# A change to a kernel

A Trainium2 kernel in raw Bass. Each change is traced through the code before it is run; then its result is given, and at the end why.

## The inputs

From the reference program:

~~~python
D_MODEL = 1024
BATCH = 1
SEQ = 256
DEPTH = 1
GRID_W = 64
CTX_LEN = 256
NORM_EPS = 1e-6
ROPE_BASE = 10000.0
MASK_VALUE = -1e30
DA_HEADS = 4
DA_HEAD_DIM = 64
Q_BLOCK = 128
WA_HEADS = 8
WA_KV_HEADS = 2
WA_GROUP = WA_HEADS // WA_KV_HEADS
WA_HEAD_DIM = 64
WINDOW = 128
BAND_BLOCK = WINDOW
QA_COLS = DA_HEADS * 2 * DA_HEAD_DIM
KA_COLS = DA_HEADS * 2 * DA_HEAD_DIM
VA_COLS = DA_HEADS * 2 * DA_HEAD_DIM
QB_COLS = WA_HEADS * WA_HEAD_DIM
KB_COLS = WA_KV_HEADS * WA_HEAD_DIM
VB_COLS = WA_KV_HEADS * WA_HEAD_DIM
IN_COLS = QA_COLS + KA_COLS + VA_COLS + QB_COLS + KB_COLS + VB_COLS
SPLIT_POINTS = [QA_COLS, QA_COLS + KA_COLS, QA_COLS + KA_COLS + VA_COLS,
                QA_COLS + KA_COLS + VA_COLS + QB_COLS,
                QA_COLS + KA_COLS + VA_COLS + QB_COLS + KB_COLS]
DA_OUT = DA_HEADS * 2 * DA_HEAD_DIM
WA_OUT = WA_HEADS * WA_HEAD_DIM
MIX_WIDTH = DA_OUT + WA_OUT
N_EXPERTS = 32
TOP_K = 4
D_EXPERT = 1024
SWIGLU_LIMIT = 7.0
MOBA_HEADS = 8
def setup_inputs(seed=0):
    out = dict(first_inputs(seed))
    for name, value in second_inputs(seed + 1).items():
        if name != "x":
            out[name + "_2"] = value
    return out
def setup_inputs(seed=0):
    import zlib
    import numpy as np
    out = dict(_drawn_inputs(seed))
    spreads = {}
    factors = {'norm1_g': 2.961,
     'lam_k1': 8.0,
     'lam_q2': 8.0,
     'sink': 64.0,
     'b_router': 3.815,
     'b_gate_up': 8.0,
     'b_down': 22.104,
     'norm_mem_2': 3.091,
     'ffn_conv_b_2': 3.446,
     'subln_g': 3.0,
     'swa_sinks_2': 4.478}
    for name, (base, spread) in spreads.items():
        noise = np.random.default_rng([zlib.crc32(name.encode()), seed]).standard_normal(out[name].shape)
        drawn = base * np.exp(spread * noise) if base else spread * noise
        out[name] = __import__('jax').numpy.asarray(drawn.astype(out[name].dtype))
    for name, factor in factors.items():
        out[name] = (out[name] * factor).astype(out[name].dtype)
    return out
~~~

## The kernel

This version passes the check below. Parts that the changes do not touch are left out, as marked.

~~~python
from contextlib import ExitStack
import numpy as np
import concourse.bass as bass
from concourse import mybir
F32 = mybir.dt.float32
F32R = mybir.dt.float32r
I32 = mybir.dt.int32
U32 = mybir.dt.uint32
ALU = mybir.AluOpType
ACT = mybir.ActivationFunctionType
AX = mybir.AxisListType
P = 128
D = 1024
# ... lines 14 to 52 left out
AT_X = 0
# ... lines 54 to 69 left out
AT_GMB, AT_GSW, AT_GME = 8192, 22272, 4096
AT_MERGED = 10240
AT_FT, AT_UB, AT_GELU, AT_FHI = 4096, 9728, 11776, 13312
# ... lines 73 to 100 left out
def build(nc, io, out):
    ctx = ExitStack()
    with ctx:
        def sb(name, shape, dt=F32):
            return ctx.enter_context(nc.sbuf_tensor(name, shape, dt))
        def sem(name):
            return ctx.enter_context(nc.semaphore(name))
# ... lines 108 to 195 left out
        xg, sgt, s_hot = buf(AT_XG, KC, 2 * SLOTS), buf(AT_SGT, T), buf(AT_S, TT, 2, SLOTS)
        sg_hot, esel = buf(AT_SG, TT, 2 * SLOTS), buf(AT_SEL, SLOTS)
        memT, bias = buf(AT_MEM, KC, T), buf(AT_BIAS, 8, 384)
        b_gu, b_dn = buf(AT_BGU, 2 * D_EXPERT), buf(AT_BDN, D)
        g_e, lin_e, sig_e, u_e, a_e = (buf(x, 512) for x in (AT_G, AT_LIN, AT_SIGM, AT_U, AT_A))
        aT_e, y_e = buf(AT_AT, 4, P), buf(AT_Y, 512)
        sq_m = buf(AT_PT + 1536, 2, T)
        w_scaled, w_shift = buf(AT_KME, KC, N_EXPERTS), buf(AT_KME + 256, KC, N_EXPERTS)
        x_tm, diag = buf(AT_X, TT, D), buf(AT_DIAG, TT, P)
        g2_diag, g2_rows = buf(AT_G2D, KC, P), buf(AT_G2, 512)
        final_row, post_row, last_row = buf(AT_GROW, D), buf(AT_POSTROW, D), buf(AT_LASTROW, D)
        unread_tm = {"mix": buf(AT_S2, D), "post": buf(AT_QMB, D), "last": buf(AT_H, D)}
        step_tm = {"post": buf(AT_GME, TT, D), "last": buf(AT_UB, TT, D)}
        h, k_me, v_me = buf(AT_H, KC, T), buf(AT_KME, 4, T), buf(AT_VME, TT, 512)
        q_mb, k_mb, v_mb = buf(AT_QMB, 4, T), buf(AT_KMB, 4, T), buf(AT_VMB, TT, 512)
        q_sw, k_sw, v_sw = buf(AT_QSW, 4, T), buf(AT_KSW, 2, T), buf(AT_VSW, TT, P)
        q_me = buf(AT_QME, 4, T)
        s_c, e_c = buf(AT_S2, 2, 2, T), buf(AT_E2, 2, 2, T)
        pT_c = [buf(AT_PT2 + 512 * b, 2, 2, P) for b in range(2)]
        oT = [q_mb, q_sw, q_me]
        gate = [buf(AT_GMB, KC, T), buf(AT_GSW, KC, T), buf(AT_GME, KC, T)]
        merged = buf(AT_MERGED, KC, T)
        fT = buf(AT_FT, FC, T)
        x_hi, h_lo = buf(AT_HI, KC, T, of=arena_r), buf(AT_H, KC, T, of=arena_r)
        merged_lo = buf(AT_MERGED, KC, T, of=arena_r)
        f_hi, f_lo = buf(AT_FHI, FC, T, of=arena_r), buf(AT_FT, FC, T, of=arena_r)
        u_gate = [buf(AT_UB + 1024 * b, 2, T) for b in range(2)]
        u_val = [buf(AT_UB + 1024 * b + 512, 2, T) for b in range(2)]
        gelu = buf(AT_GELU, 2, T)
        small_in, x_in, ctx_in, bucket_in = sem("small_in"), sem("x_in"), sem("ctx_in"), sem("bucket_in")
        slot_full = [sem(f"slot_full{i}") for i in range(RING)]
        ada_mm, moe_units = sem("ada_mm"), sem("moe_units")
        mem_in, bgu_in, bdn_in = sem("mem_in"), sem("bgu_in"), sem("bdn_in")
        bias_out, bias_in, sw_bias_in = sem("bias_out"), sem("bias_in"), sem("sw_bias_in")
        dve_chain = sem("dve_chain")
        ones_set, cs_zero, csig_set, cs_set, bgu_zero = (sem("ones_set"), sem("cs_zero"), sem("csig_set"),
                                                         sem("cs_set"), sem("bgu_zero"))
        brow_mm, brow_set = sem("brow_mm"), sem("brow_set")
        sq_set, sq_used = sem("sq_set"), sem("sq_used")
        ms_set, root_set = sem("ms_set"), sem("root_set")
        lam_set, lame_set, subln_set = sem("lam_set"), sem("lame_set"), sem("subln_set")
        ada_row, ada_t, ada_col = sem("ada_row"), sem("ada_t"), sem("ada_col")
        hx_x, hx_c, scaled1 = sem("hx_x"), sem("hx_c"), sem("scaled1")
        proj_mm, proj_dve, proj_act = sem("proj_mm"), sem("proj_dve"), sem("proj_act")
        sc_mm, max_set, exp_set, p_set = sem("sc_mm"), sem("max_set"), sem("exp_set"), sem("p_set")
        sinkexp_set = sem("sinkexp_set")
        pt_mm, pt_set, pv_mm, pv_set = sem("pt_mm"), sem("pt_set"), sem("pv_mm"), sem("pv_set")
        ov_set, osq_set, oms_set, oroot_set, yda_set = (sem("ov_set"), sem("osq_set"), sem("oms_set"),
                                                        sem("oroot_set"), sem("yda_set"))
        out_mm, x1_set = sem("out_mm"), sem("x1_set")
        router_set, consts_mm = sem("router_set"), sem("consts_mm")
        log_mm, log_set, top_set, tope_set, route_set = (sem("log_mm"), sem("log_set"), sem("top_set"),
                                                         sem("tope_set"), sem("route_set"))
        tm_set = sem("tm_set")
        rank_mm, most_set = sem("rank_mm"), sem("most_set")
        gt_mm, gt_set, bdn_set = sem("gt_mm"), sem("gt_set"), sem("bdn_set")
        g2_set, g2_mm, rows_in, x2_mm, z_set = (sem("g2_set"), sem("g2_mm"), sem("rows_in"), sem("x2_mm"),
                                                sem("z_set"))
        sum_set, diag_set, turn_mm, mo_mm = sem("sum_set"), sem("diag_set"), sem("turn_mm"), sem("mo_mm")
        w_hi_set, w_lo_set, part_mm, c_act = sem("w_hi_set"), sem("w_lo_set"), sem("part_mm"), sem("c_act")
        h_hi_set, h_lo_set = sem("h_hi_set"), sem("h_lo_set")
        mg_hi_set, mg_lo_set, f_hi_set, f_lo_set = (sem("mg_hi_set"), sem("mg_lo_set"), sem("f_hi_set"),
                                                    sem("f_lo_set"))
        kv_mm, kv_act, x1_mm, bias_mm = sem("kv_mm"), sem("kv_act"), sem("x1_mm"), sem("bias_mm")
        kvw_in = {"k": sem("keys_in"), "v": sem("values_in")}
# ... lines 261 to 267 stand in the diff
        quarter_in = {(q, i): sem(f"quarter_in{q}{i}") for q in (1, 2) for i in range(3)}
        gather_mm, x_ready, s_ready, sel_ready = sem("gather_mm"), sem("x_ready"), sem("s_ready"), sem("sel_ready")
        sg_ready, h_free, g_ready, sig_ready = sem("sg_ready"), sem("h_free"), sem("g_ready"), sem("sig_ready")
        u_ready, a_ready, at_mm, at_ready = sem("u_ready"), sem("a_ready"), sem("at_mm"), sem("at_ready")
        sgt_mm, sgt_ready, y_ready = sem("sgt_mm"), sem("sgt_ready"), sem("y_ready")
        more_done, shifted = sem("more_done"), sem("shifted")
        more_full = {at: sem(f"more_full{at}") for at in PAIRS}
        def units(stream, plan):
            at, out_ = 0, []
            for _, _, _, n_ in plan:
                out_.append(io[stream][at:at + P * n_].rearrange("(p n) -> p n", p=P))
                at += P * n_
            return out_
        w_gu, w_dn = io["w_gate_up"], io["w_down"]
        first, second, memory = units("first", FIRST), units("second", SECOND), units("memory", MEMORY)
        def unit_dst(index, src):
            return ring[:, index, 0:src.shape[1]]
        WIDE_FROM = U_MOD2 + 2
        WIDE = RING - RING1
        SLOT_1 = [u % RING1 if u < WIDE_FROM else RING1 + u - WIDE_FROM if u < WIDE_FROM + WIDE else (u - WIDE) % RING1
                  for u in range(U_MOE)]
        def filled(u):
            return 16 * SLOT_1[:u + 1].count(SLOT_1[u])
        def fills1(at):
            return SLOT_1.count(at)
        def last_in(at):
            return max(u for u in range(U_MOE) if SLOT_1[u] == at)
        def filled_c(c):
            at = SLOT_C[c % RING2]
            return 16 * (fills1(at) + (N_EXPERTS if at in PAIRS else 0) + c // RING2 + 1)
        JOBS = ([("qa", 0), ("qa", 1)] + [("ka", i) for i in range(4)] + [("va", i) for i in range(4)]
                + [("qb", 0), ("qb", 1), ("kb", 0), ("vb", 0), ("vt", 0)])
        ROPED = [i for i, (n, _) in enumerate(JOBS) if n[0] in "qk"]
        COPIED = [i for i, (n, _) in enumerate(JOBS) if n[0] in "kv"]
        EARLY = 10
        MEM_JOB = 4
        BIAS_JOB = 2
        COL_BANKS = (6, 4, 3, 2)
        ROW_BANKS = (5, 7)
        PARTS1 = [(U_IN + u, 512, m) for u in range(4) for m in range(4)] + [(U_IN + 4, 2 * P, m) for m in range(2)]
        N_PARTS1 = len(PARTS1)
        JOB_PARTS = ([(0, 1), (2, 3)] + [(4 + i,) for i in range(4)] + [(8 + i // 2 * 2, 9 + i // 2 * 2) for i in range(4)]
                     + [(12, 13), (14, 15), (16,), (17,), ()])
        LAST_JOB = [max(n for n, parts in enumerate(JOB_PARTS) if p in parts) for p in range(N_PARTS1)]
        def part1(p, of):
            u, width, m = PARTS1[p]
            return of[:, SLOT_1[u], 0:KC * width].rearrange("p (k n) -> p k n", k=KC)[:, :, P * m:P * m + P]
        def split_after(n):
            free = [p for p in range(HI_PARTS, N_PARTS1) if LAST_JOB[p - HI_PARTS] == n]
            return free
        def upto(jobs, n):
            return sum(j <= n for j in jobs)
        N_DA, N_AT = 8, 16
        def step_a(a):
            return (a // 4, a % 4) if a < N_DA else ((a - N_DA) % 2, (a - N_DA) // 2)
        def p_upto(a):
            return a + 1 if a < N_DA else N_DA + 2 * (a - N_DA + 1)
        TURNS = []
        for a in range(N_AT + 2):
            if 1 <= a <= N_AT:
                TURNS.append(("p", a - 1, 0))
                if a - 1 >= N_DA:
                    TURNS.append(("p", a - 1, 1))
        TURNS += [("y", 0, 0), ("y", 1, 0)]
        def turn(kind, a, c=0):
# ... lines 333 to 381 left out
        def chain(engine, done):
            count = [0]
            def link(ins):
                count[0] += 1
                ins.then_inc(done, 1)
                engine.wait_ge(done, count[0])
# ... lines 388 to 396 left out
        def _(sp):
            def load(u, dst, src):
# ... lines 399 to 403 left out
                sp.dma_start(dst, src).then_inc(slot_full[at], 16)
# ... lines 405 to 425 left out
                pair_of(0, w_gu[N_EXPERTS - 1, 1], slot_full)
                for q, e in ((1, N_EXPERTS - 2), (2, N_EXPERTS - 1)):
                    sp.wait_ge(moe_units, (N_EXPERTS - 1) * UNITS_EXPERT - 2 + q)
                    whole = ring[:, PAIRS[q]:PAIRS[q] + 2, :].rearrange("p a n -> p (a n)")
                    for i in range(4):
                        at = slice(SLOT // 2 * i, SLOT // 2 * i + SLOT // 2)
                        sp.dma_start(whole[:, at], w_dn[e][:, at]).then_inc(
                            quarter_in[q, i] if i < 3 else slot_full[PAIRS[q]], 16)
            sp.dma_start(xT, io["xT"]).then_inc(x_in, 16)
            sp.dma_start(hx[:, :, T:2 * T], io["ctxT"]).then_inc(ctx_in, 16)
            for u, src in enumerate(first):
                if u == U_IN + 4:
                    sp.dma_start(memT, io["memT"]).then_inc(mem_in, 16)
                load(u, unit_dst(SLOT_1[u], src), src)
                if u == U_OUT:
                    for at in (PAIRS[0], PAIRS[0] + 1):
                        sp.wait_ge(*freed[last_in(at)])
                    pair_of(0, w_gu[0, 0], slot_full)
            for q, src in ((1, w_gu[0, 1]), (2, w_gu[1, 0])):
                for at in (PAIRS[q], PAIRS[q] + 1):
                    sp.wait_ge(*freed[last_in(at)])
                pair_of(q, src, slot_full)
            sp.wait_ge(x1_mm, TT)
            for i in range(3):
                load_memory(i)
            sp.wait_ge(most_set, 1)
            count = sp.value_load(most_i[0:1, 0:1], min_val=0, max_val=T)
            sp.wait_ge(bias_mm, 1)
            sp.dma_start(final_row, io["rows"][:, 0, :]).then_inc(rows_in, 16)
            stream()
            with sp.If(count > SLOTS):
                with sp.Fori(1, ROUNDS_MORE + 1) as r:
                    with sp.Fori(0, N_EXPERTS) as e:
                        for q, src in ((0, w_gu[e, 0]), (1, w_gu[e, 1]), (2, w_dn[e])):
                            sp.wait_ge(moe_units, (r * N_EXPERTS + e) * UNITS_EXPERT + (q - 2))
                            pair_of(q, src, more_full)
                sp.wait_ge(moe_units, (ROUNDS_MORE + 1) * N_EXPERTS * UNITS_EXPERT)
            for c, src in enumerate(second):
                at = SLOT_C[c % RING2]
                if c < RING2:
                    sp.wait_ge(moe_units, UNITS_EXPERT * (N_EXPERTS - 1) + 1 + PAIRS.index(at // 2 * 2))
                else:
                    sp.wait_ge(*freed_c[c - RING2])
                sp.dma_start(unit_dst(at, src), src).then_inc(slot_full[at], 16)
            for t in range(TT):
                for half in range(2):
                    sp.wait_ge(o_set, 2 * t + half + 1)
                    at = slice(512 * half, 512 * half + 512)
                    sp.dma_start(out[:, t, at], x_tm[:, t, at]).then_inc(o_out, 16)
            sp.wait_ge(o_out, 16 * 2 * TT)
        def bias_loads(engine, group, landed):
            for qt in range(TT):
                keys, at = P * (qt + 1), P * qt
                for quad in range(4):
                    q_last = P * qt + 32 * quad + 31
                    src = bass.AP(bias_rows, 512 * 8 * group + T - 1 - q_last, [[1, 32], [512, 8], [1, keys]])
                    engine.dma_start(bias[32 * quad:32 * quad + 32, :, at:at + keys], src).then_inc(landed, 16)
        BIAS_LOADS = 4 * TT
        @block.gpsimd
        def _(pool):
            nc.gpsimd.memset(eps[:, 0:1], EPS).then_inc(ones_set, 1)
            nc.gpsimd.memset(eps[:, 1:2], 4 * EPS).then_inc(ones_set, 1)
            nc.gpsimd.memset(ones[:], 1.0).then_inc(ones_set, 1)
            nc.gpsimd.memset(cs, 0.0).then_inc(cs_zero, 1)
            pool.wait_ge(pv_mm, N_AT)
# ... lines 491 to 496 stand in the diff
                return nc.tensor.matmul(out_, lhsT, rhs, start=start, stop=stop, **kw)
            def sum_squares(norm, src, bank, width, k0=0, k1=KC):
                for k in range(k0, k1):
                    pe.wait_ge(sq_set, KC * norm + k + 1)
                    mm(ps[:, bank, 0:width], ones[:], src[:, k % 2, :], k == 0, k == KC - 1).then_inc(sq_used, 1)
            def keep_warm(bank, count):
                for _ in range(count):
                    mm(ps[:, bank, 0:T], ident, cos, True, True)
            pe.wait_ge(ones_set, 3)
            sum_squares(NORM1, sq, 7, 2 * T)
            def ada_rows(n, bank):
                u = n if n < 4 else U_MOD2 + n - 4
                w = slot(SLOT_1[u], KC)
                pe.wait_ge(slot_full[SLOT_1[u]], filled(u))
                if n:
                    pe.wait_ge(ada_row, n)
                for k in range(KC):
                    for j in range(4):
                        last = mm(ps[32 * j:32 * j + 32, bank, 0:P], cs[:, k, :], w[:, k, P * j:P * j + P],
                                  k == 0, k == KC - 1)
                last.then_inc(ada_mm, 1)
            def ada_turn(n, bank):
                pe.wait_ge(ada_row, n + 1)
                if n > 4:
                    pe.wait_ge(ada_col, n)
                nc.tensor.transpose(ps[:, bank, 0:P], modrow[:, n % 2, :], ident).then_inc(ada_t, 1)
            pe.wait_ge(cs_set, 1)
            for n in range(4):
                ada_rows(n, 5)
                ada_turn(n, COL_BANKS[n])
            keep_warm(0, 6)
            def split_product(o, hi, lo, x_hi_, x_lo_, first, last):
                mm(o, hi, x_hi_, first, False, skip_group_check=True)
                mm(o, hi, x_lo_, False, False, skip_group_check=True)
                return mm(o, lo, x_hi_, False, last, skip_group_check=True)
            def project(n):
                name, i = JOBS[n]
                if n >= 2:
                    pe.wait_ge(proj_dve, upto(ROPED, n - 2))
                    if upto(COPIED, n - 2):
                        pe.wait_ge(proj_act, upto(COPIED, n - 2))
                bank = ps[:, n % 2, :]
                if name == "vt":
                    pe.wait_ge(proj_act, upto(COPIED, n - 1))
                    for t in range(4):
                        last = nc.tensor.transpose(bank[:, P * t:P * t + P], vb_t[:, P * t:P * t + P], ident)
                    last.then_inc(proj_mm, 1)
                    return
                if name == "va":
                    p = JOB_PARTS[n][0]
                    pe.wait_ge(w_lo_set, p + 2)
                    u, _, m = PARTS1[p]
                    w_hi = w_high[:, p % HI_PARTS:p % HI_PARTS + 2].rearrange("p c k n -> p k c n")
                    w_lo = ring_r[:, SLOT_1[u], :].rearrange("p (k n) -> p k n", k=KC)[:, :, P * m:P * m + 2 * P]
                    for c in range(2):
                        t = 2 * (i % 2) + c
                        tok = slice(P * t, P * t + P)
                        for k in range(KC):
                            last = split_product(bank[:, T * c:T * c + T], hx_hi[:, k, tok], hx_lo[:, k, tok], w_hi[:, k],
                                                 w_lo[:, k], k == 0, k == KC - 1)
                else:
                    wide = T if name[0] == "q" else 2 * T
                    for c, p in enumerate(JOB_PARTS[n]):
                        w_hi, w_lo = part_hi(p), part1(p, ring_r)
                        pe.wait_ge(w_lo_set, p + 1)
# ... lines 562 to 882 left out
            for k in range(KC):
                if k >= 4:
                    pe.wait_ge(h_lo_set, 2 * KC + k - 3)
                for t in range(TT):
                    last = turned(x_tm, t, k)
# ... lines 888 to 1026 left out
            for t in range(TT):
                pe.wait_ge(diag_set, TT + t + 1)
                for k in range(KC):
                    if t and k >= 4:
                        pe.wait_ge(h_lo_set, 3 * KC + k - 3)
                    last = turned(x_tm, t, k)
# ... lines 1033 to 1056 left out
        def _(act):
# ... lines 1058 to 1065 left out
            def square(norm, k, dst, src, scale=1.0):
                if k >= 2:
                    act.wait_ge(sq_used, KC * norm + k - 1)
                A(dst, src, ACT.Square, scale=scale).then_inc(sq_set, 1)
# ... lines 1070 to 1159 left out
            def copy_memory(n):
                act.wait_ge(kv_mm, n + 1)
                kind, i, part_ = chunk(n)
                dst = k_me[:, n] if kind == "k" else v_me[:, part_, T * (i - 2):T * (i - 2) + T]
                A(dst, ps[:, 2, 0:T], ACT.Copy).then_inc(kv_act, 1)
# ... lines 1165 to 1290 left out
            def copy_c(n):
# ... lines 1292 to 1298 left out
                if name == "kvsw":
# ... lines 1300 to 1302 left out
                    dst, src = v_sw, ps[:, bank_c(n), T:2 * T].rearrange("p (a b) -> p a b", a=2)
                elif name == "vmb":
                    dst, src = v_mb[:, :, T * i:T * i + T], pair
                else:
                    to = {"qmb": q_mb, "kmb": k_mb, "qsw": q_sw, "qme": q_me}[name]
                    dst, src = to[:, 2 * i:2 * i + 2], pair
                A(dst, src, ACT.Copy).then_inc(c_act, 1)
            def square_tm(stage, n, src, total, scale=1.0):
                if n:
                    act.wait_ge(sum_set, n)
                A(unread_tm[stage].rearrange("p (a b) -> p a b", a=2), src, ACT.Square, scale=scale,
# ... lines 1314 to 1325 left out
                square_tm("mix", t, banks_tm(4 + 2 * t), sums_mix[:, 1, t:t + 1])
            for t in range(TT):
                act.wait_ge(z_set, t + 1)
                square_tm("mix", TT + t, halves(x_tm[:, t]), sums_mix[:, 0, t:t + 1])
            act.wait_ge(ms_set, 1)
            A(roots_mix[:], roots_mix[:], ACT.Sqrt).then_inc(root_set, 1)
            load_table(ACT.Exp)
            split_hi_part(HI_PARTS - 1)
            for k in range(KC):
                turned_hi(k, col("mix_pre"), 0)
            for n in range(C_EARLY):
                copy_c(n)
                if n + 2 <= C_EARLY:
                    split_hi(n + 2)
            def copy_turn_c(s):
                kind, j, qt, keys, heads = step_c(s)
                nk = keys // P
                act.wait_ge(c_pt, s + 1)
                if s >= 2:
                    act.wait_ge(c_pv, s - 1)
                A(pT_c[s % 2][:, 0:heads, 0:nk, :], ps[:, 2, 0:P * heads * nk].rearrange("p (a b c) -> p a b c", a=heads, b=nk),
                  ACT.Copy).then_inc(c_pts, 1)
            for a in range(N_C + 2):
                if a < N_C:
                    kind, j, qt, keys, heads = step_c(a)
                    b = a % 2
                    act.wait_ge(c_max, a + 1)
                    if a >= 2:
                        act.wait_ge(c_pt, a - 1)
                    for c in range(heads):
                        src = s_c[:, b, c, 0:keys] if kind < 2 else ps[:, 4 + 2 * b, 0:keys]
                        A(e_c[:, b, c, 0:keys], src, ACT.Exp, bias=negm[:, b, c:c + 1],
                          scale=MEM_SCALE if kind == 2 else 1.0, accum_out=esum[:, b, c:c + 1]).then_inc(c_exp, 1)
                    if kind == 1:
                        for c in range(heads):
                            A(esink[:, b, c:c + 1], col("swa_sink")[:, 2 * j + c:2 * j + c + 1], ACT.Exp,
                              bias=negm[:, b, c:c + 1]).then_inc(c_sink, 1)
                if c_filler(a) is not None:
                    split_hi(c_filler(a) + 1)
                    copy_c(c_filler(a))
                if 1 <= a <= N_C:
                    copy_turn_c(a - 1)
                if a >= 2:
                    kind, j, qt, keys, heads = step_c(a - 2)
                    act.wait_ge(c_pv, a - 1)
                    A(oT[kind][:, j, P * qt:P * qt + P], ps[:, 3, 0:P], ACT.Copy).then_inc(c_pvs, 1)
            load_table(ACT.Sqrt)
            act.dma_start(post_row, io["rows"][:, 1, :]).then_inc(rows_in, 16)
            act.dma_start(last_row, io["rows"][:, 2, :]).then_inc(rows_in, 16)
            split_hi(J_OUT + 1)
            for i in range(4):
                act.wait_ge(mg_set, 4 + i + 1)
                A(x_hi[:, 2 * i:2 * i + 2], merged[:, 2 * i:2 * i + 2], ACT.Copy).then_inc(mg_hi_set, 1)
            def root_tm(done, sums, roots, t, twice=0):
                act.wait_ge(sum_set, done)
                A(roots[:, t:t + 1], sums[:, t:t + 1], ACT.Sqrt, bias=eps[:, twice:twice + 1],
                  scale=(4.0 if twice else 1.0) / D).then_inc(root_set, 1)
            for n in range(2, 5):
                split_hi(J_OUT + n)
            for t in range(TT):
                if t:
                    act.wait_ge(part_mm, 2 * J_OUT + KC)
                else:
                    act.wait_ge(mo_mm, 1)
                square_tm("post", 2 * TT + t, banks_tm(4 + 2 * t), sums_post[:, t:t + 1], scale=0.5)
                root_tm(2 * TT + t + 1, sums_post, roots_post, t, twice=1)
            split_hi_part(2 * J_UP + 2)
            for t in range(TT):
                act.wait_ge(x3_set, t + 1)
                square_tm("post", 3 * TT + t, halves(x_tm[:, t]), sums_ffn[:, t:t + 1])
                root_tm(3 * TT + t + 1, sums_ffn, roots_ffn, t)
            load_table(ACT.Gelu_apprx_tanh)
            split_hi_part(2 * J_UP + 3)
            for k in range(KC):
                turned_hi(k, col("ffn_pre"), KC)
            def hidden_hi(n):
                act.wait_ge(f_set, n + 1)
                A(f_hi[:, 2 * n:2 * n + 2], fT[:, 2 * n:2 * n + 2], ACT.Copy).then_inc(f_hi_set, 1)
            for n in range(FC // 2):
                if n >= 2:
                    act.wait_ge(f_set, n - 1)
                for two in range(2):
                    act.wait_ge(part_mm, done(J_UP + 2 * n + two))
                    for c in range(2):
                        ch = FC * two + 2 * n + c
                        A((u_gate, u_val)[two][n % 2][:, c], ps[:, UP_BANK + 2 * (n % 2) + two, T * c:T * c + T], ACT.Identity,
                          bias=col("conv_b")[:, ch:ch + 1],
                          scale=col("conv_w")[:, 88 + ch:89 + ch]).then_inc(tap2_set, 1)
                    split_hi(J_UP + 2 * n + two + 2)
                act.wait_ge(conv_set, 2 * n + 1)
                if n >= 1:
                    act.wait_ge(f_set, n)
                A(gelu, u_gate[n % 2], ACT.Gelu_apprx_tanh).then_inc(gelu_set, 1)
                if n >= 1:
                    hidden_hi(n - 1)
            hidden_hi(FC // 2 - 1)
            for j in range(J_DN + 2, N_JOBS):
                split_hi(j)
            load_table(ACT.Sqrt)
            for t in range(TT):
                act.wait_ge(y_mm, t + 1)
                square_tm("last", 4 * TT + t, banks_tm(2 * t), sums_last[:, t:t + 1])
                root_tm(4 * TT + t + 1, sums_last, roots_last, t)
        @block.vector
        def _(dve):
            V = nc.vector
            link = chain(dve, dve_chain)
            dve.wait_ge(small_in, 16)
            lam4 = col("lam").rearrange("p (a b d) -> p a b d", a=2, b=2)
            link(V.tensor_tensor(lamw[:], lam4[:, :, 0], lam4[:, :, 1], ALU.mult))
            V.tensor_reduce(lamv[:, 0:2], lamw[:], AX.X, ALU.add).then_inc(lam_set, 1)
            dve.wait_ge(csig_set, 1)
            dve.wait_ge(cs_zero, 1)
            cvec = col("cvec").rearrange("p (k v) -> p k v", v=2)
            V.tensor_tensor(cs[:, :, 0:2], cvec, csig[:].rearrange("p (k v) -> p k v", v=2),
                            ALU.mult).then_inc(cs_set, 1)
            V.tensor_scalar(subln_s[:], col("subln"), 1.0 - LAM_INIT, None, ALU.mult).then_inc(subln_set, 1)
            neg_lam = lamv[:, 1:2]
            dve.wait_ge(root_set, 1)
            link(V.reciprocal(r1, rope1))
            for k in range(KC):
                V.tensor_tensor(hx[:, k, 0:T], xT[:, k], r1[:, 0:T], ALU.mult)
                last = V.tensor_tensor(hx[:, k, T:2 * T], hx[:, k, T:2 * T], r1[:, T:2 * T], ALU.mult)
            link(last)
            rinv = nrm[:, 0]
            def inverse_rms(norm):
                dve.wait_ge(root_set, norm + 1)
                link(V.reciprocal(rinv, nrm[:, 1]))
            def times(dst, src, g):
                return V.scalar_tensor_tensor(dst, src, g, rinv, ALU.mult, ALU.mult)
            def ada_columns(n, bank):
                dve.wait_ge(ada_t, n + 1)
                src = ps[:, bank, 0:P].rearrange("p (j v) -> p j v", j=4)[:, :, 0:2]
                b_mod = col("b_mod")[:, 4 * n:4 * n + 4].unsqueeze(2).to_broadcast([P, 4, 2])
                V.tensor_tensor(modcol[:, 4 * n:4 * n + 4, :], src, b_mod, ALU.add).then_inc(ada_col, 1)
            for n in range(4):
                ada_columns(n, COL_BANKS[n])
            dve.wait_ge(ada_col, 4)
            V.scalar_tensor_tensor(scale1[:], modcol[:, 8:16, :], 1.0,
                                   col("norm1_g").unsqueeze(2).to_broadcast([P, KC, 2]), ALU.add,
# ... lines 1466 to 1476 left out
            def modulated(k, half):
                at = slice(T * half, T * half + T)
                V.tensor_scalar(hx[:, k, at], hx[:, k, at], scale1[:, k, half:half + 1], modcol[:, k, half:half + 1],
                                ALU.mult, ALU.add).then_inc((hx_x, hx_c)[half], 1)
# ... lines 1481 to 1495 left out
            def rope(n):
                if n in ROPED:
# ... lines 1498 to 1510 left out
                    if name == "kb":
                        for kv in range(2):
                            rows_ = slice(HD * kv, HD * kv + HD)
                            for half in range(2):
                                last = V.tensor_tensor(kb[HD * half:HD * half + HD, kv, 0:T], rope1[rows_, 0:T],
                                                       shuf[rows_, 0:T], ALU.add)
                    else:
                        dst = (qa if name == "qa" else qb)[:, 2 * i:2 * i + 2] if nt == 2 else ka[:, i:i + 1, 0:T]
                        last = V.tensor_tensor(dst, wide(rope1[:, 0:w]), wide(shuf[:, 0:w]), ALU.add)
# ... lines 1520 to 1528 left out
            def maxima(a):
# ... lines 1530 to 1533 left out
                if a >= N_DA:
                    far = banks[:, :, P:2 * P] if qt == 0 else banks[:, :, 0:P]
                    link(V.tensor_tensor(far, far, col("wmask")[:, P * qt:P * qt + P].unsqueeze(1).to_broadcast([P, 2, P]),
                                         ALU.add))
# ... lines 1538 to 1544 left out
            def normalise(s):
                b = s % 2
                dve.wait_ge(exp_set, 2 * (s + 1))
                if s < N_DA:
# ... lines 1549 to 1551 left out
                    V.scalar_tensor_tensor(e_a[:, b, 0], e_a[:, b, 0], rsum[:, b, 0:1], e_a[:, b, 1], ALU.mult,
                                           ALU.add).then_inc(p_set, 1)
                else:
                    dve.wait_ge(sinkexp_set, 2 * (s - N_DA + 1))
                    link(V.tensor_tensor(tot[:], esum[:, b], esink[:, b], ALU.add))
# ... lines 1557 to 1560 left out
            for a in range(N_AT + 1):
# ... lines 1562 to 1565 left out
                if a == 0:
                    dve.wait_ge(lame_set, 1)
                    link(V.tensor_tensor(lamv[:, 0:1], lamv[:, 3:4], lamv[:, 2:3], ALU.subtract))
                    link(V.tensor_scalar(lamv[:, 1:2], lamv[:, 0:1], -LAM_INIT, None, ALU.add))
# ... lines 1570 to 1574 left out
                if a in (6, 10):
# ... lines 1576 to 1578 left out
                    link(V.tensor_reduce(part_, heads(o_sq), AX.X, ALU.add))
                    V.tensor_scalar(part_, part_, 1.0 / P, EPS, ALU.mult, ALU.add).then_inc(oms_set, 1)
# ... lines 1581 to 1591 left out
            link(V.scalar_tensor_tensor(scale2[:], modcol[:, 32:40, 0], 1.0, col("norm2_g"), ALU.add, ALU.mult))
# ... lines 1593 to 1595 left out
            for n in (4, 2, 1):
                last = V.tensor_tensor(w_shift[:, 0:n], w_shift[:, 0:n], w_shift[:, n:2 * n], ALU.add)
# ... lines 1598 to 1601 left out
            for m in range(KC):
                dve.wait_ge(out_mm, m // 2 + 1)
                V.scalar_tensor_tensor(xT[:, m], ps[:, m // 2 % 2, T * (m % 2):T * (m % 2) + T], modcol[:, 16 + m, 0:1],
                                       xT[:, m], ALU.mult, ALU.add).then_inc(x1_set, 1)
                if m == 1:
                    dve.wait_ge(sq_set, KC * NORM2 + 2)
                    V.tensor_tensor(squares, x1_sq[:, 0], x1_sq[:, 1], ALU.add).then_inc(sq_used, 1)
                elif m % 2:
                    for k in (m - 1, m):
                        dve.wait_ge(sq_used, KC * NORM2 + k - 1)
                        dve.wait_ge(sq_set, KC * NORM2 + k + 1)
                        V.tensor_tensor(squares, squares, x1_sq[:, k], ALU.add).then_inc(sq_used, 1)
                if m == 1:
# ... lines 1615 to 1619 left out
                    V.tensor_tensor(router_c[:], ps[:, 2, 0:N_EXPERTS], col("b_router"), ALU.add)
# ... lines 1621 to 1626 left out
            for t in range(TT):
                last = V.scalar_tensor_tensor(logits[:, t], ps[:, 3, 32 * t:32 * t + 32], roots_2[:, t:t + 1], router_c[:],
                                              ALU.mult, ALU.add)
# ... lines 1630 to 1644 left out
            for t in range(TT):
                last = V.tensor_reduce(chosen[:, t], pick[:, t].rearrange("p k e -> p e k"), AX.X, ALU.add)
# ... lines 1647 to 1655 left out
            for t in range(TT):
                last = V.tensor_reduce(gates[:, t, 0:N_EXPERTS], pick[:, t].rearrange("p k e -> p e k"), AX.X, ALU.add)
# ... lines 1658 to 1660 left out
            link(V.scalar_tensor_tensor(rank[:, :, 0:N_EXPERTS], ps[:, 3, 128:192].rearrange("p (a b) -> p a b", a=TT), 1.0,
                                        chosen[:], ALU.add, ALU.mult))
            link(V.tensor_scalar(rank[:, :, 0:N_EXPERTS], rank[:, :, 0:N_EXPERTS], -1.0, None, ALU.add))
# ... lines 1664 to 1679 left out
            def hidden_act(n, freed, after=None):
# ... lines 1681 to 1688 left out
                V.scalar_tensor_tensor(u_e, lin_e, 1.0, g_e, ALU.add, ALU.mult).then_inc(u_ready, 1)
# ... lines 1690 to 1692 left out
            def more_dve(r):
                V.tensor_scalar(rank[:], rank[:], -float(SLOTS), None, ALU.add).then_inc(shifted, 1)
# ... lines 1695 to 1759 left out
            for t in range(TT):
                dve.wait_ge(sum_set, t + 1)
                V.tensor_tensor(halves(x_tm[:, t]), banks_tm(4 + 2 * t), halves(final_row), ALU.mult).then_inc(z_set, 1)
            dve.wait_ge(sum_set, 2 * TT)
            V.tensor_scalar(roots_mix[:, 1], sums_mix[:, 1], 1.0 / D, EPS, ALU.mult, ALU.add)
            link(V.tensor_scalar(eps_mix[:], sums_mix[:, 1], EPS / D, EPS * EPS, ALU.mult, ALU.add))
            V.scalar_tensor_tensor(roots_mix[:, 0], sums_mix[:, 0], 1.0 / D, eps_mix[:], ALU.mult,
                                   ALU.add).then_inc(ms_set, 1)
# ... lines 1768 to 1779 left out
            for t in range(TT):
                V.tensor_scalar(x_tm[:, t], x_tm[:, t], roots_mix[:, 1, t:t + 1], None, ALU.mult)
# ... lines 1782 to 1784 left out
            def maxima_c(a):
# ... lines 1786 to 1791 left out
                    link(V.stream_shuffle(flat, flat, reverse32))
                dve.wait_ge(c_sc, a + 1)
                src = banks
                if kind < 2:
                    src = s_c[:, b, :, 0:keys]
                    link(V.scalar_tensor_tensor(src, banks, QK_SCALE, bias[:, 2 * j:2 * j + 2, P * qt:P * qt + keys],
                                                ALU.mult, ALU.add))
                link(V.tensor_reduce(mx[:, b, 0:heads], src, AX.X, ALU.max))
                if kind == 1:
                    link(V.tensor_tensor(mx[:, b], mx[:, b], col("swa_sink")[:, 2 * j:2 * j + 2], ALU.max))
                V.tensor_scalar(negm[:, b, 0:heads], mx[:, b, 0:heads], -MEM_SCALE if kind == 2 else -1.0, None,
                                ALU.mult).then_inc(c_max, 1)
            def normalise_c(s):
                kind, j, qt, keys, heads = step_c(s)
                b = s % 2
                dve.wait_ge(c_exp, sum(step_c(x)[4] for x in range(s + 1)))
                total = esum[:, b, 0:heads]
                if kind == 1:
                    dve.wait_ge(c_sink, 2 * (s - 15))
                    link(V.tensor_tensor(tot[:], esum[:, b], esink[:, b], ALU.add))
                    total = tot[:]
                link(V.reciprocal(rsum[:, b, 0:heads], total))
                for c in range(heads):
                    last = V.tensor_scalar(e_c[:, b, c, 0:keys], e_c[:, b, c, 0:keys], rsum[:, b, c:c + 1], None, ALU.mult)
                last.then_inc(c_p, 1)
            part = [buf(AT_E2 + 512 * b, 2, T) for b in range(2)]
            def merge(n):
                b, i = n // 4, n % 4
                chunks = slice(2 * i, 2 * i + 2)
                dve.wait_ge(br_mm, n + 1)
                src = ps[:, n % 2, :].rearrange("p (a b) -> p a b", a=2)
                dst = gate[0][:, chunks] if b == 0 else part[n % 2]
                V.scalar_tensor_tensor(dst, gate[b][:, chunks], 1.0, src, ALU.add, ALU.mult).then_inc(br_used, 1)
                if b:
                    dve.wait_ge(br_used, n + 1)
                    if b == 2:
                        dve.wait_ge(mg_set, n - 7)
                    V.tensor_tensor(merged[:, chunks], (gate[0] if b == 1 else merged)[:, chunks], part[n % 2],
                                    ALU.add).then_inc(mg_set, 1)
            def merged_low(i):
                dve.wait_ge(mg_hi_set, i + 1)
                V.tensor_tensor(merged_lo[:, 2 * i:2 * i + 2], merged[:, 2 * i:2 * i + 2],
                                x_hi[:, 2 * i:2 * i + 2].bitcast(F32), ALU.subtract).then_inc(mg_lo_set, 1)
            for a in range(N_C + 1):
                if a < N_C:
                    maxima_c(a)
                if a >= 1:
                    normalise_c(a - 1)
                if c_filler(a) is not None:
                    split_lo(c_filler(a) + 1)
                if a >= BR_STEP:
                    merge(a - BR_STEP)
            for n in range(N_C + 1 - BR_STEP, 12):
                merge(n)
                if n == 5:
                    split_lo(J_OUT + 1)
                if n >= 9:
                    merged_low(n - 9)
            merged_low(3)
            for n in range(3):
                split_lo(J_OUT + n + 2)
            def step_of(stage, t, bank, roots, row, done, at=slice(0, D)):
                part_ = step_tm[stage][:, t, at]
                if at.stop - at.start == D:
# ... lines 1856 to 1862 stand in the diff
                dve.wait_ge(root_set, NORM_MIX + 2 + t)
                link(V.reciprocal(roots_post[:, t:t + 1], roots_post[:, t:t + 1]))
                step_of("post", t, 4 + 2 * t, roots_post, post_row, x3_set)
            split_lo_part(2 * J_UP + 2)
            for t in range(TT):
                dve.wait_ge(root_set, NORM_MIX + 2 + TT + t)
                link(V.reciprocal(roots_ffn[:, t:t + 1], roots_ffn[:, t:t + 1]))
                V.tensor_scalar(diag[:, t], ident, roots_ffn[:, t:t + 1], None, ALU.mult).then_inc(diag_set, 1)
            for k in range(KC):
                turned_lo(k, col("ffn_pre"), 3 * KC)
            split_lo_part(2 * J_UP + 3)
            def product(n):
                dve.wait_ge(gelu_set, n + 1)
                dve.wait_ge(conv_set, 2 * n + 2)
                V.tensor_tensor(fT[:, 2 * n:2 * n + 2], gelu, u_val[n % 2], ALU.mult).then_inc(f_set, 1)
            def hidden_lo(n):
                dve.wait_ge(f_hi_set, n + 1)
                V.tensor_tensor(f_lo[:, 2 * n:2 * n + 2], fT[:, 2 * n:2 * n + 2],
                                f_hi[:, 2 * n:2 * n + 2].bitcast(F32), ALU.subtract).then_inc(f_lo_set, 1)
            for n in range(FC // 2):
                for two in range(2):
                    u = (u_gate, u_val)[two][n % 2]
                    for tap, late in ((1, 1), (0, 2)):
                        for c in range(2):
                            ch = FC * two + 2 * n + c
                            src = ps[:, UP_BANK + 2 * (n % 2) + two, T * c:T * c + T]
                            if tap:
                                dve.wait_ge(tap2_set, 4 * n + 2 * two + 2)
                            last = V.scalar_tensor_tensor(u[:, c, late:T], src[:, 0:T - late],
                                                          col("conv_w")[:, 44 * tap + ch:44 * tap + ch + 1], u[:, c, late:T],
                                                          ALU.mult, ALU.add)
                        if tap:
                            link(last)
                        else:
                            last.then_inc(conv_set, 1)
                    split_lo(J_UP + 2 * n + two + 2)
                if n >= 1:
                    product(n - 1)
                if n >= 2:
                    hidden_lo(n - 2)
            product(FC // 2 - 1)
            hidden_lo(FC // 2 - 2)
            hidden_lo(FC // 2 - 1)
            for j in range(J_DN + 2, N_JOBS):
                split_lo(j)
            for t in range(TT):
                dve.wait_ge(root_set, NORM_MIX + 2 + 2 * TT + t)
                link(V.reciprocal(roots_last[:, t:t + 1], roots_last[:, t:t + 1]))
                for half in range(2):
                    step_of("last", t, 2 * t, roots_last, last_row, o_set, slice(512 * half, 512 * half + 512))
def chunks_first(v):
    return np.asarray(v).reshape(-1, P).T
def features_first(x):
    return np.ascontiguousarray(np.asarray(x)[0].T.reshape(KC, P, T).transpose(1, 0, 2))
def everywhere(v):
    return np.broadcast_to(np.asarray(v).reshape(1, -1), (P, np.asarray(v).size))
def shape_constants():
    f = np.float32
    p = np.arange(P)
    tok = np.arange(T)
    nf = HD // 4
    inv = (f(10000.0) ** (-np.arange(nf, dtype=f) / f(nf))).astype(f)
    row = (p % HD) < HD // 2
    pos = np.where(row[:, None], (tok // GRID_W)[None], (tok % GRID_W)[None]).astype(f)
    angle = (pos * inv[p % nf][:, None]).astype(f)
# ... lines 1928 to 1956 left out
    for name, src in (("b_mod", "b_mod"), ("norm1_g", "norm1_g"), ("norm2_g", "norm2_g"),
                      ("mix_pre", "norm_mix_pre_2"), ("ffn_pre", "norm_ffn_pre_2"),
                      ("mem_g", "norm_mem_2"), ("subln", "subln_g"),
                      ("conv_w", "ffn_conv_w_2"), ("conv_b", "ffn_conv_b_2")):
# ... lines 1961 to 1964 left out
    for name, src in (("sink", "sink"), ("swa_sink", "swa_sinks_2"), ("b_router", "b_router")):
# ... lines 1966 to 1993 left out
~~~

## The check

Each version is built for the chip and then run in the instruction-level simulator with its race detector on. The run must end, and the outputs must be finite and agree with the reference within bounds. A version can fail by a data race, a semaphore race, a deadlock, NaN or inf, wrong values, a read of memory that it has not written, or a refusal by the build. The simulator fills memory that was never written with NaN and refuses most reads of bytes that still belong to an earlier tile.

## Change 1, to the kernel above

~~~diff
--- before.py
+++ after.py
@@ -261,7 +261,7 @@
         c_sc, c_max, c_exp, c_sink, c_p = sem("c_sc"), sem("c_max"), sem("c_exp"), sem("c_sink"), sem("c_p")
         c_pt, c_pts, c_pv, c_pvs = sem("c_pt"), sem("c_pts"), sem("c_pv"), sem("c_pvs")
         br_mm, br_used, mg_set = sem("br_mm"), sem("br_used"), sem("mg_set")
-        x3_set = sem("x3_set")
+        x3_set, mix_step = sem("x3_set"), sem("mix_step")
         tap2_set, conv_set, gelu_set, f_set = (sem("tap2_set"), sem("conv_set"),
                                                       sem("gelu_set"), sem("f_set"))
         y_mm, o_set, o_out = sem("y_mm"), sem("o_set"), sem("o_out")
@@ -491,6 +491,8 @@
             nc.gpsimd.memset(b_gu, 0.0).then_inc(bgu_zero, 1)
             pool.wait_ge(c_max, 8)
             bias_loads(pool, 1, sw_bias_in)
+            pool.wait_ge(mix_step, 1)
+            nc.gpsimd.tensor_tensor(x_tm[:, 0], x_tm[:, 0], step_tm["post"][:, 0], ALU.add).then_inc(x3_set, 1)
         @block.tensor
         def _(pe):
             def mm(out_, lhsT, rhs, start, stop, **kw):
@@ -1856,7 +1858,11 @@
                     src, dst, g = banks_tm(bank), halves(part_), halves(row)
                 else:
                     src, dst, g = ps[:, bank + at.start // 512, :], part_, row[:, at]
-                link(V.scalar_tensor_tensor(dst, src, roots[:, t:t + 1], g, ALU.mult, ALU.mult))
+                ins = V.scalar_tensor_tensor(dst, src, roots[:, t:t + 1], g, ALU.mult, ALU.mult)
+                if stage == "post" and t == 0:
+                    ins.then_inc(mix_step, 1)
+                    return
+                link(ins)
                 V.tensor_tensor(x_tm[:, t, at], x_tm[:, t, at], part_, ALU.add).then_inc(done, 1)
             dve.wait_ge(rows_in, 48)
             for t in range(TT):
~~~

### Trace

1. Hunks in order.
   - Hunk 1 adds the semaphore `mix_step` beside `x3_set`.
   - Hunk 2 appends to the Pool stream a wait `mix_step >= 1` and an in-place add on `x_tm[:, 0]` with `step_tm["post"][:, 0]`, incrementing `x3_set` by 1.
   - Hunk 3 changes `step_of`. For stage "post", t = 0, the product increments `mix_step` and returns; every other call keeps the linked product and the DVE add that increments `done`.

2. Does the `mix_step` handshake close? The DVE issues `ins.then_inc(mix_step, 1)` once, for t = 0 only. Stage "last" passes the `stage == "post"` test as false, so there is no second increment. Pool waits for 1. One writer and one value mean the wait has a single meaning, and the increment sits on the producing instruction, so the product in `step_tm["post"][:, 0]` has landed when Pool reads it.

3. Are the Pool operands legal? `x_tm` is `buf(AT_X, TT, D)` and `step_tm["post"]` is `buf(AT_GME, TT, D)`. Neither is built from `ps`, which is the array the PSUM accesses use, so GpSimd's lack of a PSUM path does not bite. Each operand is [128, 1024] and ALU.add is an ordinary `tensor_tensor`. `x_tm[:, 0]` was last written by the printed `V.tensor_scalar(x_tm[:, t], ..., roots_mix...)` on the DVE, far ahead of the `mix_step` increment in the DVE stream, with linked instructions between them. The lines just after that write (1782 to 1784) are left out.

4. Can Pool fail to reach the new wait? Before it stand `pool.wait_ge(c_max, 8)` and the second `bias_loads`. `c_max` is incremented by `maxima_c`, which the DVE runs before any "post" step, and nothing printed in that stage waits on the new add. No cycle appears here.

5. Does the early `return` break the `link` count? `count[0]` rises only inside `link`, and the same call waits on that value. Skipping one call lowers both sides together. The next DVE instructions, for t = 1, use `roots_post[:, 1:2]`, banks 6 and 7 and `step_tm["post"][:, 1]`, none of them dependent on the t = 0 product.

6. Who now increments `x3_set`, and what do its waits mean? Before, both increments came from the DVE: t = 0 then t = 1, in one stream. Now increment I0 comes from Pool (row 0 added) and increment I1 from the DVE, `V.tensor_tensor(x_tm[:, 1, at], ...).then_inc(done, 1)` (row 1 added). The consumer is ACT:
   `act.wait_ge(x3_set, t + 1)` followed by `square_tm("post", 3 * TT + t, halves(x_tm[:, t]), ...)`.
   For t = 0 the wait is for 1, meant to say that row 0 is ready. I1 alone brings the semaphore to 1.

7. Does another line force I0 before I1? The DVE path to I1 is `dve.wait_ge(root_set, NORM_MIX + 3)`, the reciprocal, the linked product, then the add. That root comes from ACT's `root_tm` for t = 1, in the loop that finishes before ACT's first `x3_set` wait. ACT's t = 1 turn waits for `part_mm` at `2 * J_OUT + KC` and for `sum_set`; on the printed lines neither leads back to Pool. The DVE never waits on Pool after `mix_step`. So Pool's add and the DVE's t = 1 path run side by side, unordered.

8. Is the inverted order plausible in time? By the Trainium skill's GPSIMD page a two-input elementwise add costs about 2.6 cycles per element, roughly 2.2 µs for 1024 elements plus dispatch. The DVE needs a reciprocal and two 1024-element passes, each a little over 1 µs, plus any wait for the root. The two are close, so either increment may come first. If I1 wins, ACT squares `x_tm[:, 0]` while Pool is writing it, and `sums_ffn[:, 0]` is wrong or racy.

9. Correction of scope for later users: at `x3_set >= 2` both increments are needed, so ACT's t = 1 turn is sound. The later overwrite of AT_GME through `fT` (AT_FT is also 4096) is reached only through `gelu_set`, which ACT raises after that wait, so Pool's read of the product is safe there. Any use of `x3_set` inside left-out lines cannot be judged.

10. Weighing. Legality, counts and progress hold. The fault is `act.wait_ge(x3_set, 1)`, which two unordered increments from Pool and the DVE can satisfy. That ambiguity exists on every schedule; the clash on `x_tm[:, 0]` is its consequence and needs the losing order. The forecast is a report of a semaphore race on `x3_set`, with a data race on `x_tm[:, 0]` second in likelihood.

Verdict before the run: it fails with a semaphore race (chance of passing: 4 in 100).

### Result

The version failed with a semaphore race.

~~~text
SemaphoreRace: Activation (I-8267) waits for semaphore $208 x3_set >= 1, which can be met by Pool (I-345) (incremented it to 1) and also by DVE (I-9913) (incremented it to 2): on hardware the wait may pass after either.
~~~

## Trying a fix

Steps 6 and 7 found it: Activation's `x3_set >= 1` on $208 is met by Pool (I-345) or DVE (I-9913), unordered. The repair must put the DVE increment after Pool's. A DVE wait before its "post" add does that and keeps the total of two.

~~~diff
--- before.py
+++ after.py
@@ -1864,4 +1864,6 @@
                     return
                 link(ins)
+                if stage == "post":
+                    dve.wait_ge(x3_set, 1)
                 V.tensor_tensor(x_tm[:, t, at], x_tm[:, t, at], part_, ALU.add).then_inc(done, 1)
             dve.wait_ge(rows_in, 48)
~~~

Only Pool can raise `x3_set` to 1, and the DVE increment follows it, so Activation's first wait means row 0. The Pool add needs only `mix_step`, raised before the DVE waits, so no cycle appears. The wait also orders Pool before the later DVE add on `x_tm[:, 0]` in stage "last". The remaining risk is an access to `x_tm[:, 0]` in left-out lines that `mix_step` does not order before Pool's add, which seems unlikely. Chance of passing: 92 in 100.

The patched version passed the check.

The run confirms the forecast: the race is gone and no deadlock appeared, though the patched version was not run on a chip. The patch cures the fault with more order than the rows need. The DVE's row 1 add, and all DVE work after it, now wait for Pool's row 0 add; the row 1 reciprocal and product still need not. The forecast's remark on left-out accesses to `x_tm[:, 0]` was a guess. Its sentence that the repair must put the DVE increment after Pool's is too strict: a separate semaphore for row 0, or a wait for 2 in both of ACT's turns, would also take away the double meaning.

## Why change 1 failed

The rule, from the message, is that a wait which increments from two unordered engines can each meet is a semaphore race. Before the change both increments of `x3_set` came from the DVE stream, row 0 first, so a count of 1 could only mean row 0.

A chip would be harmed in the losing order (not run): the Trainium skill's architecture page says engines run in parallel unless a semaphore orders them, so ACT could square row 0 before or during Pool's add.

The trace in hindsight. Steps 6 and 7 decided it: step 6 found the two sources of `x3_set`, and step 7 showed that no printed line orders them.

Step 8's times are estimates; which increment comes first on a chip is not known from these runs. Step 3's statement about the last write of `x_tm[:, 0]`, and step 5's statement that nothing in the t = 1 path depends on the t = 0 product, hold as far as the printed lines go, and the verdict does not rest on them.

The clash on `x_tm[:, 0]`, ranked second in step 10, cannot occur between Pool's add and ACT's square in the patched version: the DVE's increment now follows Pool's, so ACT's wait for 1 covers Pool's add.

To carry over. When one of several increments of a counting semaphore moves to another engine, check whether each lower threshold can still be met only by the increment it was meant for; if nothing orders the two engines, the wait no longer says which row is ready.
